# A change to a kernel

A Trainium2 kernel in raw Bass. Each change is traced through the code before it is run; then its result is given, and at the end why.

## The inputs

From the reference program:

~~~python
D_MODEL = 1024
BATCH = 1
SEQ = 1024
DEPTH = 1
HEAD_DIM = 64
ATTN_HEADS = 8
ATTN_W = ATTN_HEADS * HEAD_DIM
CONV_W = 256
MEM_HEADS = 4
MEM_W = MEM_HEADS * HEAD_DIM
MIX_W = ATTN_W + CONV_W + MEM_W
N_MEM = 256
DILATED_PATTERNS = ((128, 1), (512, 4), (2048, 16))
ROPE_THETA = 500000.0
ROT_DIM = HEAD_DIM // 4
CONV_K = 31
FFN_CONV_K = 3
D_FF = 2816
IN_COLS = 3 * ATTN_W + 2 * CONV_W + MEM_W
SPLITS = (ATTN_W, 2 * ATTN_W, 3 * ATTN_W, 3 * ATTN_W + 2 * CONV_W)
NORM_EPS = 1e-6
NEG_INF = -1e30
GRID_W = 64
CTX_LEN = 256
ROPE_THETA_2 = 10000.0
F32 = jnp.float32
A_HEADS = 4
A_QK = HEAD_DIM
A_V = 2 * HEAD_DIM
A_QBLOCK = 128
B_HEADS = 4
B_DK = HEAD_DIM // 2
B_DV = HEAD_DIM
B_GATE_RANK = 16
B_GATE_TAU = 16.0
B_CHUNK = 64
C_HEADS = 4
C_DH = HEAD_DIM
NA_ROWS = 8
NA_COLS = 16
A_WIDTH = A_HEADS * A_V
B_WIDTH = B_HEADS * B_DV
C_WIDTH = C_HEADS * C_DH
MIX_WIDTH = A_WIDTH + B_WIDTH + C_WIDTH
IN_WIDTH = sum(IN_SIZES)
N_GROUPS = 4
EXPERTS_PER_GROUP = 8
TOP_K = 2
def setup_inputs(seed=0):
    out = dict(first_inputs(seed))
    for name, value in second_inputs(seed + 1).items():
        if name != "x":
            out[name + "_2"] = value
    return out
def setup_inputs(seed=0):
    import zlib
    import numpy as np
    out = dict(_drawn_inputs(seed))
    spreads = {}
    factors = {'mix_norm_g': 5.757,
     'mem_norm_g': 8.0,
     'q_norm_g': 8.0,
     'k_norm_g': 8.0,
     'mq_norm_g': 8.0,
     'mk_norm_g': 8.0,
     'conv_dw_b': 4.134,
     'conv_ln_g': 5.199,
     'conv_ln_b': 6.263,
     'ffn_norm_g': 3.53,
     'ffn_dw_b': 3.458,
     'b_mod_2': 2.802,
     'norm1_g_2': 8.0,
     'norm2_g_2': 5.651,
     'diff_lambda_2': 4.728,
     'diff_sub_g_2': 43.133,
     'gla_w_decay_2': 3.892,
     'gla_b_decay_2': 8.0,
     'gla_norm_g_2': 8.0,
     'na_rel_bias_2': 64.0,
     'b_router_group_2': 8.0,
     'b_router_expert_2': 27.761,
     'final_g_2': 8.823}
    for name, (base, spread) in spreads.items():
        noise = np.random.default_rng([zlib.crc32(name.encode()), seed]).standard_normal(out[name].shape)
        drawn = base * np.exp(spread * noise) if base else spread * noise
        out[name] = jnp.asarray(drawn.astype(out[name].dtype))
    for name, factor in factors.items():
        out[name] = (out[name] * factor).astype(out[name].dtype)
    return out
~~~

## The kernel

This version passes the check below. Parts that the changes do not touch are left out, as marked.

~~~python
from contextlib import ExitStack
import numpy as np
import concourse.bass as bass
from concourse import mybir
F32 = mybir.dt.float32
I32 = mybir.dt.int32
U32 = mybir.dt.uint32
U8 = mybir.dt.uint8
ACT = mybir.ActivationFunctionType
ALU = mybir.AluOpType
AX = mybir.AxisListType
P = 128
T = 1024
D = 1024
KD = D // P
NMEM = 256
NCTX = 256
FF = 2816
KF = FF // P
# ... lines 20 to 25 stand in the diff
class Phase:
    def __init__(self, nc, tag):
        self.nc, self.tag, self.ctx, self.sems = nc, tag, ExitStack(), []
    def __enter__(self):
        return self
    def __exit__(self, *e):
        self.nc.clear_and_free_semaphores(self.sems)
        self.nc.all_engine_barrier(sem_only=True)
        return self.ctx.__exit__(*e)
    def sb(self, name, shape, dt=F32):
        return self.ctx.enter_context(self.nc.sbuf_tensor(f"{self.tag}_{name}", shape, dt))
    def ps(self, name, shape, dt=F32):
        return self.ctx.enter_context(self.nc.psum_tensor(f"{self.tag}_{name}", shape, dt))
    def sem(self, name):
        self.sems.append(self.nc.alloc_semaphore(f"{self.tag}_{name}"))
        return self.sems[-1]
class Steps:
    def __init__(self, eng, sem):
        self.eng, self.sem, self.n, self.i, self.k = eng, sem, 0, None, 0
# ... lines 45 to 63 left out
class Weights:
    def __init__(self, nc, sb, tag, w_dram, K, count, first=0):
# ... lines 66 to 68 left out
        self.ready = [nc.alloc_semaphore(f"{tag}_w_ready{u}") for u in range(self.R)]
# ... lines 70 to 81 left out
        for dst, src, sem in self.copies:
            sp.dma_start(dst, src).then_inc(sem, 16)
def attention(nc, tag, cst, pairs, q, keys, v, KT, diff=None, scratch=None, ahead=None):
# ... lines 85 to 102 left out
    with Phase(nc, tag) as ph:
# ... lines 104 to 122 left out
        s_ready, max_ready, p_ready, d_ready = (ph.sem(s) for s in ("s_ready", "max_ready", "p_ready", "d_ready"))
        t_ready, t_free, o_ready, o_free, step = (ph.sem(s) for s in ("t_ready", "t_free", "o_ready", "o_free", "step"))
        half_done = ph.sem("half_done") if packed else None
        with nc.Block() as block:
# ... lines 127 to 131 left out
            def _(pe):
# ... lines 133 to 150 left out
                def turn(i, which):
                    for g in which:
                        group, j = groups[g], i * ng + g
                        if g == 0 or (diff is None and group[0][0] != groups[g - 1][0][0]):
                            pe.wait_ge(d_ready, i + 1)
# ... lines 156 to 161 left out
                def values(j, part=0, of=1):
                    m = j // 2
                    if part == 0:
                        pe.wait_ge(t_free, (4 * j + 4) * ng)
                        if j >= PO:
                            pe.wait_ge(o_free, j - PO + 1)
                    o = o_banks[j % PO]
                    for x in range(seen):
                        if not part * seen < (x + 1) * of <= (part + 1) * seen:
                            continue
                        for u in range(heads):
                            M = P // heads
                            mm = nc.tensor.matmul(o[M * u:M * u + M, :], v[:, x, m * P + M * u:m * P + M * u + M],
                                                  probT[j % PT][:, u, x, :], start=(x == 0), stop=(x == seen - 1))
                    if part == of - 1:
                        mm.then_inc(o_ready, 1)
# ... lines 178 to 256 left out
def dilated_attention(nc, din, cst, pairs, q, k, v, y_dram, y_filled):
# ... lines 258 to 262 left out
    with Phase(nc, "a1") as ph:
# ... lines 264 to 281 left out
        with nc.Block() as block:
# ... lines 283 to 295 left out
            def _(pe):
# ... lines 297 to 325 left out
                def values(j, part=0, of=1):
                    m, half = j // 2, j % 2
                    if part == 0:
                        pe.wait_ge(t_free, 8 * j + 8)
                        if j == 0:
                            pe.wait_ge(vc_in, 16 * 16)
                        if j >= 2:
                            pe.wait_ge(o_free, j - 1)
                    for y, (kind, a, b) in enumerate(parts):
                        if not part * len(parts) <= y * of < (part + 1) * len(parts):
                            continue
                        for u in range(2):
                            mine = probT[:, j % PT, u].rearrange("p t n -> p (t n)").rearrange("p (x n) -> p x n", n=P)
                            o = o_ps[64 * u:64 * u + 64, j % 2, :]
                            f = slice(m * P + 64 * u, m * P + 64 * u + 64)
                            if kind == "class":
                                lhsT, rhs = vc[:, a, b, f], mine[:, 2 + b:16:4, 32 * a:32 * a + 32]
                                o = o.rearrange("p (t n) -> p t n", t=4)[:, :, 32 * a:32 * a + 32]
                            else:
                                first, end = max(4 * a - 3, 0), min(4 * a + 1, 14)
                                lhsT, rhs = v[:, (4 * half + a) % tiles, f], mine[:, first:end:3, :]
                                o = o[:, max(a - 1, 0) * P:min(a + 1, 4) * P]
                            mm = nc.tensor.matmul(o, lhsT, rhs, start=(y == 0), stop=(y == len(parts) - 1))
                    if part == of - 1:
                        mm.then_inc(o_ready, 1)
# ... lines 351 to 430 left out
def near_attention(nc, din, cst, q, k, kx, v2, vn, bias, bias_in, scratch, ahead, other, other_den, gain):
# ... lines 432 to 439 left out
    with Phase(nc, "an") as ph:
# ... lines 441 to 455 left out
        with nc.Block() as block:
# ... lines 457 to 474 left out
            def _(pe):
# ... lines 476 to 504 left out
                def values(j, part=0, of=1):
                    m, R = j // 2, j % 2
                    if part == 0:
                        pe.wait_ge(t_free, 12 * j + 12)
                        if j == 0:
                            pe.wait_ge(vn_in, 16 * 16)
                        if j >= 1:
                            pe.wait_ge(o_free, j)
                    for y, (kind, a, b) in enumerate(parts):
                        if not part * len(parts) <= y * of < (part + 1) * len(parts):
                            continue
                        for u in range(2):
                            o, f = o_ps[64 * u:64 * u + 64, :], slice(m * P + 64 * u, m * P + 64 * u + 64)
                            if kind == "ctx":
                                lhsT, rhs = v[:, TT + b, f], probT[:, j % PT, u, :, a * P:(a + 1) * P]
                            else:
                                lhsT = vn[:, 4 * (a // 2) + R + b, 256 * (a % 2) + f.start:256 * (a % 2) + f.stop]
                                rhs = probT[:, j % PT, u, a, b * P:(b + 1) * P]
                                o = o[:, a * P:(a + 1) * P]
                            mm = nc.tensor.matmul(o, lhsT, rhs, start=(y == 0), stop=(y == len(parts) - 1))
                    if part == of - 1:
                        mm.then_inc(o_ready, 1)
# ... lines 527 to 659 left out
def front(nc, din, cst, pack, vec, vecs, n, proj, conv, km, v, vm, big20, spare):
# ... lines 661 to 673 left out
    with Phase(nc, tag) as ph:
# ... lines 675 to 697 left out
        acc = ph.ps("acc", [P, 2, T])
# ... lines 699 to 707 left out
        product_done, copied, added, weights_added, tokens_added = (ph.sem(x) for x in (
# ... lines 709 to 748 left out
        with nc.Block() as block:
# ... lines 750 to 809 left out
            def _(pe):
# ... lines 811 to 857 left out
                def rows(j):
                    kind, t = tiles[j]
# ... lines 860 to 968 left out
            def _(act):
# ... lines 970 to 994 left out
                def keep_rows(j):
                    kind, t = tiles[j]
# ... lines 997 to 1082 left out
            def _(dve):
                st = Steps(dve, step)
                V = nc.vector
                def keep(j):
                    kind, c = tiles[j]
# ... lines 1088 to 1170 left out
                B11, B12, B21, B22 = b11, b12, b21, b22
                t1, t2, t3, t4 = (token_sums_of[x] for x in ("t1", "t2", "t3", "t4"))
                def weight_sum(p, name):
                    a11, a12, a21, a22, s1 = (quarter(p, x) for x in ("a11", "a12", "a21", "a22", "s1"))
# ... lines 1175 to 1193 left out
                def assemble(p, step_):
# ... lines 1195 to 1198 left out
                    def add(out, old, kind):
                        dve.wait_ge(product_done, before + KINDS.index(kind) + 1)
                        V.tensor_tensor(out, old, bank(before + KINDS.index(kind)), ALU.add).then_inc(added, 1)
# ... lines 1202 to 1274 left out
                V.tensor_tensor(t1, B12, B11, ALU.subtract).then_inc(tokens_added, 1)
                dve.wait_ge(tokens_added, 1)
                V.tensor_tensor(t2, B22, t1, ALU.subtract).then_inc(tokens_added, 1)
                V.tensor_tensor(t3, B22, B12, ALU.subtract).then_inc(tokens_added, 1)
# ... lines 1279 to 1318 left out
                dve.sem_inc(S_free, 1)
# ... lines 1320 to 1324 left out
                for c in range(2):
                    V.scalar_tensor_tensor(out=conv[:, c, :], in0=conv[:, c, :], scalar=vecs["ln_g"][:, c:c + 1],
                                           in1=ssum[:], op0=ALU.mult, op1=ALU.mult).then_inc(ln_done, 1)
                norm("m", 1)
                invert("km")
                rope(1)
                norm("km", 0)
                norm("km", 1)
def mid(nc, din, vecs, cst, h, hidden, po, V, w_down, down_ready, x_back, h_dram, h_back):
    tag = "fm"
    W = KD * 2 * P
    n_po, n_up = KD, KF
    items = [("po", j) for j in range(n_po)] + [("f", 0, 0), ("tok",), ("f", 0, 1), ("rstd",)]
    pos = {x: p for p, x in enumerate(items)}
    by_act = [x[0] in ("tok", "rstd") for x in items]
    with Phase(nc, tag) as ph:
        low = V[:, KF * P:KF * P + 4 * T].rearrange("p (k t) -> p k t", k=4)
# ... lines 1342 to 1347 left out
        wp, wp_ready = po.w, po.ready
        ph.sems += wp_ready
        flat = wp[:].rearrange("p r k n -> p (r k n)")
        mixed = [hidden[:, 4:8, :], hidden[:, 12:16, :]]
        po_B = [[x[:, :, y * BANK:(y + 1) * BANK] for y in range(2)] for x in mixed]
        po_T = [hidden[:, x:x + 2, :].rearrange("p a (b n) -> p (a b) n", b=2) for x in (8, 10, 16, 18)]
        po_S = [[hidden[:, 2 * x + y // 2, y % 2 * BANK:(y % 2 + 1) * BANK].rearrange("p (k n) -> p k n", k=4) for y in range(4)]
                for x in range(2)]
        po_P = [hidden[:, 20, x * BANK:(x + 1) * BANK] for x in range(2)]
        po_U = [hidden[:, 21, x * BANK:(x + 1) * BANK] for x in range(2)]
        first_half, last_half = slice(0, BANK), slice(BANK, T)
        raw = flat[:, 0:2 * T].rearrange("p (s t) -> p s t", s=2)
        y = flat[:, 2 * T:4 * T].rearrange("p (s t) -> p s t", s=2)
        diag = flat[:, 0:T].rearrange("p (t n) -> p t n", t=TT)
        ring = ph.ps("ring", [P, 4, T])
        banks = ring[:].rearrange("p r (a n) -> p (r a) n", a=2)
        B = [[x[:, :, y * BANK:(y + 1) * BANK] for y in range(2)] for x in (low, high[:])]
        tsum = [h[:, 2 * a:2 * a + 2, :].rearrange("p a (b n) -> p (a b) n", b=2) for a in range(4)]
        p1, u2 = (low[:, k, BANK:2 * BANK] for k in range(2))
        end = KF * P + 4 * T
        wsum = [[V[:, a * BANK:(a + 1) * BANK] for a in range(4)],
                [low[:, 2, BANK:2 * BANK], V[:, 4 * BANK:5 * BANK], low[:, 3, BANK:2 * BANK], V[:, end:end + BANK]]]
        wsum = [[x.rearrange("p (k n) -> p k n", k=4) for x in row] for row in wsum]
        up_ready = [ph.sem("up_ready0"), ph.sem("up_ready1")]
        done, dve_kept, act_kept, scaled, squared, sum_added, tok_ready, tok_inverted, rstd_ready, step = (ph.sem(s) for s in (
            "done", "dve_kept", "act_kept", "scaled", "squared", "sum_added", "tok_ready", "tok_inverted", "rstd_ready", "step"))
        middle, conved, silu_done, hid_done = (ph.sem(s) for s in ("middle", "conved", "silu_done", "hid_done"))
# ... lines 1375 to 1384 left out
        def product_done(i, j):
            return 2 + 7 * (i - 1) + j + 1
# ... lines 1387 to 1395 left out
        def wait_product_kept(eng, i, j):
            if j == 0:
                eng.wait_ge(p1_kept, i)
            else:
                eng.wait_ge(product_kept, 6 * (i - 1) + j)
        with nc.Block() as block:
            @block.sync
            def _(sp):
                def load_up(i):
                    if i == 1:
                        sp.wait_ge(sum_added, KD)
                    if i >= 2:
                        sp.wait_ge(hid_done, i - 1)
# ... lines 1409 to 1412 left out
                    sp.dma_start(wp[:, j % 4], din["w_out"][j].rearrange("p (k n) -> p k n", k=KD)).then_inc(wp_ready[j % 4], 16)
                for k in range(KD):
                    sp.wait_ge(dve_kept, k + 1)
# ... lines 1416 to 1424 stand in the diff
            def _(pe):
                def begin(x):
# ... lines 1427 to 1477 left out
                for i in range(1, n_up):
# ... lines 1479 to 1482 left out
                    for j, (wj, bj) in enumerate(products):
                        q = 7 * (i - 1) + j
                        if q >= 8:
                            wait_product_kept(pe, *divmod(q - 8 + 7, 7))
# ... lines 1487 to 1490 left out
                            if i == 1:
                                pe.wait_ge(tsum_ready, 1)
# ... lines 1493 to 1498 stand in the diff
                    act.wait_ge(po_done, 7 * m + 1)
                    nc.scalar.activation(po_P[m % 2], po_bank(m, 0), ACT.Copy).then_inc(po_first, 1)
# ... lines 1501 to 1514 left out
                for i in range(n_up):
                    taps = up[:, i % 2, W:W + 8]
                    if i:
                        act.wait_ge(done, product_done(i, 0))
# ... lines 1519 to 1521 left out
                    for s in range(2):
                        if i:
                            act.wait_ge(raw_ready, 2 * (i - 1) + s + 1)
                        else:
                            wait_kept(act, pos["f", i, s])
                        if i:
                            act.wait_ge(hid_done, i)
# ... lines 1529 to 1534 left out
            def _(dve):
                st = Steps(dve, step)
                V_ = nc.vector
                def add_square(k):
                    dve.wait_ge(squared, k + 1)
                    if k == 0:
                        dve.sem_inc(sum_added, 1)
# ... lines 1542 to 1558 left out
                dve.wait_ge(x_back, 16)
                u, v = po_U
                for m in range(n_po // 2):
# ... lines 1562 to 1581 left out
                    dve.sem_inc(dve_kept, 1)
                    V_.tensor_scalar(n[ca], h[:, ca, :], vecs["ffn_g"][:, ca:ca + 1], None, ALU.mult).then_inc(scaled, 1)
                    st.done(V_.tensor_tensor(h21, h21, v, ALU.add))
                    kept(V_.tensor_tensor(h21, h21, of(6), ALU.subtract), 7)
                    dve.sem_inc(dve_kept, 1)
                    V_.tensor_scalar(n[cb], h[:, cb, :], vecs["ffn_g"][:, cb:cb + 1], None, ALU.mult).then_inc(scaled, 1)
# ... lines 1588 to 1602 left out
                def weight_sums(i):
                    s1, s2, s3, s4 = wsum[i % 2]
                    dve.wait_ge(up_ready[i % 2], 16 * (i // 2 + 1))
                    if i > 2:
                        dve.wait_ge(done, product_done(i - 2, 6))
# ... lines 1608 to 1611 left out
                def assemble(i):
                    first, last = slice(0, BANK), slice(BANK, T)
                    def add(out, j, other, op=ALU.add):
                        dve.wait_ge(done, product_done(i, j))
# ... lines 1616 to 1632 left out
                for i in range(n_up):
# ... lines 1634 to 1636 left out
                    for s in range(2):
# ... lines 1638 to 1647 left out
                                                        scalar=taps[:, 4 * s + 2:4 * s + 3], in1=y[:, s, 0:T - 1],
                                                        op0=ALU.mult, op1=ALU.add))
                        if s == 0:
# ... lines 1651 to 1656 stand in the diff
    neg_lam, sub_g = lam_out
    TR = TT + 2
    LOW = 7
    n_pair, n_mod = KD // 2, 6 * KD
    down = [(kind, m) for m in range(n_pair) for kind in ("a11", "s1", "s4", "a12")] + [("s2", m) for m in range(n_pair)]
    down += [("a22", 0)] + [("s3", m) for m in range(n_pair)] + [("a22", m) for m in range(1, n_pair)]
    at_down = {x: i for i, x in enumerate(down)}
    n_down = len(down)
# ... lines 1665 to 1674 left out
    pos = {x: p for p, x in enumerate(prods)}
    by_dve = [x[0] == "s" and x[2] > 0 for x in prods]
    first_r = pos["r", 0, 0]
    NR = 6
# ... lines 1679 to 1683 left out
    with Phase(nc, tag) as ph:
# ... lines 1685 to 1695 left out
        wd = [V[:, u * DQ:(u + 1) * DQ] for u in range(5)] + [flat[:, 2 * D:2 * D + DQ]]
        B11, B12, B21, B22 = (hidden[:, y * KH:(y + 1) * KH, x * BANK:(x + 1) * BANK] for y in range(2) for x in range(2))
# ... lines 1698 to 1703 left out
        spare = hidden[:, KF - 1, BANK:T]
        csum, cdiag = spare[:, 0:NCTX], spare[:, NCTX:2 * NCTX].rearrange("p (t n) -> p t n", t=2)
        wr = [x.rearrange("p r t -> p (r t)").rearrange("p (k n) -> p k n", k=KD) for x in (early[:], tail[:])]
        cos, sin = c_rows[:, 0, :], c_rows[:, 1, :]
        partner = sq
        nctx = vr[:, 0:TT, :].rearrange("p t n -> p (t n)").rearrange("p (k t) -> p k t", k=KD)
        acc = ph.ps("acc", [P, 2, 3 * BANK])
        banks = acc[:].rearrange("p s (a n) -> p (s a) n", a=3)
# ... lines 1712 to 1719 stand in the diff
        q_ready = [ph.sem(f"q_ready{u}") for u in range(4)]
        r_ready = [[ph.sem(f"r_ready{c}_{k}") for k in range(KD)] for c in range(2)]
        h_stored = ph.sem("h_stored")
# ... lines 1723 to 1737 left out
        def wait_tile(eng, c):
            if c in (8, 9):
                wait_kept(eng, pos["h", c, 0])
# ... lines 1741 to 1749 stand in the diff
            return 2 + m % 2, m // 2 + 1
        def loaded(eng, slot, nth):
            eng.wait_ge(d_ready[slot], 16 * nth)
        with nc.Block() as block:
            @block.sync
            def _(sp):
                def load_down(slot, tile, half):
                    sp.dma_start(wd[slot], din["w_down"][tile][:, half * DQ:(half + 1) * DQ]).then_inc(d_ready[slot], 16)
                def after(kind, m):
                    sp.wait_ge(down_done, at_down[kind, m] + 1)
# ... lines 1760 to 1762 left out
                def swap(y):
                    c = turned[y]
                    wait_tile(sp, c)
                    if y >= 2:
                        sp.wait_ge(swap_free, y - 1)
# ... lines 1768 to 1774 stand in the diff
                load_down(3, 2, 1)
                for m in range(n_pair):
                    after("s1", m)
                    sp.wait_ge(s14_ready, 2 * m + 2)
                    if m + 1 < n_pair:
                        load_down(1, 2 * m + 3, 1)
                    else:
                        load_down(1, 0, 0)
                    after("s4", m)
                    if m + 1 < n_pair:
                        load_down(4, 2 * m + 3, 0)
                    if m + 2 < n_pair:
                        load_down(a11_slot(m)[0], 2 * m + 4, 0)
# ... lines 1788 to 1832 left out
                sp.wait_ge(down_done, n_down)
                sp.dma_start(nctx, din["ctx"]).then_inc(ctx_in, 16)
                sp.wait_ge(prod_done, pos["h", 9, 0] + 1)
# ... lines 1836 to 1859 left out
            def _(pe):
                def begin(x):
                    p = pos[x]
                    if p >= NR:
                        wait_kept(pe, p - NR)
                    else:
                        pe.wait_ge(added, n_down + p - NR + 1)
                    return bank(x)
                def token_sums(x):
# ... lines 1869 to 1871 left out
                    for t in range(4):
                        mm = nc.tensor.matmul(X[:, x, t:t + 1], ssum[:, (4 * x + t) * P:(4 * x + t + 1) * P], cst["ones"][:, 0:1],
                                              start=True, stop=True)
                    mm.then_inc(tok_ready, 1)
                def spread_half(x):
                    pe.wait_ge(tok_inverted, 2 - x)
                    nc.tensor.matmul(X[:, x, :], cst["ones"], diag[:, 4 * x:4 * x + 4, :].rearrange("p t n -> p (t n)"),
                                     start=True, stop=True).then_inc(spread, 1)
                def down_product(kind, m, weights, src):
                    q = at_down[kind, m]
                    if q >= NR:
                        pe.wait_ge(added, q - NR + 1)
                    for k in range(KH):
# ... lines 1885 to 1911 stand in the diff
                loaded(pe, 2, 6)
                down_product("a22", 1, wd[2], B12)
                token_sums(1)
                loaded(pe, 4, 8)
                down_product("a22", 2, wd[4], B12)
                spread_half(1)
                loaded(pe, 0, 7)
                down_product("a22", 3, wd[0], B12)
# ... lines 1920 to 1994 left out
            def _(act):
                def square(e, x0, x1, tile, sem):
# ... lines 1997 to 1999 left out
                    act.dma_start(h_dram[:, tile, x0:x1], h[:, tile, x0:x1]).then_inc(sem, 16)
# ... lines 2001 to 2004 left out
                def shift(x):
                    for k in range(KD):
                        act.wait_ge(scaled, KD * (1 - x) + k + 1)
                        hx = h[:, k, x * BANK:(x + 1) * BANK]
                        nc.scalar.activation(hx, hx, ACT.Identity, bias=mod[:, k, 0:1]).then_inc(normed, 1)
                def keep_half(c, x):
                    act.wait_ge(prod_done, pos["h", c, x] + 1)
                    nc.scalar.activation(pr[:, c, x * BANK:(x + 1) * BANK], bank(("h", c, x)), ACT.Copy).then_inc(act_kept, 1)
                def keep_first(m):
                    act.wait_ge(prod_done, pos["s", m, 0] + 1)
                    nc.scalar.activation(pr[:, pairs[m][1], 0:BANK], bank(("s", m, 0)), ACT.Copy).then_inc(act_kept, 1)
                def keep_context(c):
                    act.wait_ge(prod_done, pos["c", c] + 1)
                    nc.scalar.activation(pc[:, c, :], bank(("c", c))[:, 0:NCTX], ACT.Copy).then_inc(act_kept, 1)
# ... lines 2019 to 2026 left out
                for u, (m, a) in enumerate(units):
                    act.wait_ge(multiplied, u + 1)
                    nc.scalar.activation(prod[:, u % 2, :], prod[:, u % 2, :], ACT.Copy,
                                         accum_out=mod[:, m:m + 1, a]).then_inc(summed, 1)
                    if (m, a + 1) not in units and m + 4 < n_mod:
                        act.dma_start(thin_w[m % 4], din["w_mod"][m + 4]).then_inc(thin_in[m % 4], 16)
                    if u == 8:
                        act.wait_ge(lam_sum, 1)
                        nc.scalar.activation(lam[:], X[:, 0, 0:2], ACT.Exp).then_inc(lam_exp, 1)
                for m in range(n_pair):
                    act.wait_ge(added, at_down["s2", m] + 1)
                    square(m, 0, T, 2 * m, h_stored)
                act.wait_ge(added, at_down["s3", 0] + 1)
                square(4, 0, T, 1, h_stored)
                for x in (1, 0):
                    for m in range(1, n_pair):
                        act.wait_ge(added, at_down["s3" if x else "a22", m] + 1)
# ... lines 2044 to 2054 left out
                nc.scalar.activation(ctok[:], X[:, 0, 0:2], ACT.Sqrt, bias=cst["eps"], scale=1.0 / D).then_inc(tok_root, 1)
# ... lines 2056 to 2081 left out
            def _(dve):
# ... lines 2083 to 2092 left out
                def sums_1_4(m):
                    a11, a12 = a11_slot(m), a12_slot(m)
                    loaded(dve, 4, m + 1)
                    loaded(dve, 1, m + 1)
                    V_.tensor_tensor(wd[1], wd[4], wd[1], ALU.add).then_inc(s14_ready, 1)
# ... lines 2098 to 2101 left out
                    V_.tensor_tensor(wd[4], wd[a12[0]], wd[4], ALU.subtract).then_inc(s14_ready, 1)
                def sum_2(m):
# ... lines 2104 to 2108 left out
                    V_.tensor_tensor(wd[w21], wd[w21], wd[w11], ALU.subtract).then_inc(s2_ready, 1)
                def sum_3(m):
# ... lines 2111 to 2113 left out
                    V_.tensor_tensor(wd[w11], wd[w11], wd[w21], ALU.subtract).then_inc(s3_ready, 1)
                def add(kind, m):
                    q = at_down[kind, m]
                    dve.wait_ge(down_done, q + 1)
# ... lines 2118 to 2132 left out
                def normalize(x):
# ... lines 2134 to 2140 left out
                    for k in range(KD):
# ... lines 2142 to 2146 left out
                        V_.scalar_tensor_tensor(out=hx, in0=hx, scalar=a1[:, k:k + 1], in1=X[:, x, :], op0=ALU.mult,
                                                op1=ALU.mult).then_inc(scaled, 1)
                l = vecs["lam"]
# ... lines 2150 to 2156 stand in the diff
                for m in range(n_pair):
                    thin(16 * m, 4)
                    add("a11", m)
# ... lines 2160 to 2164 left out
                    if m == n_pair - 1:
                        dve.wait_ge(down_done, at_down["s4", m] + 1)
                        V_.tensor_tensor(B22, B22, B12, ALU.subtract).then_inc(turned_b, 1)
                    add("s4", m)
                    thin(16 * m + 12, 4)
                    if m + 1 < n_pair:
# ... lines 2171 to 2177 stand in the diff
                sum_2(2)
                add("s2", 1)
                sum_2(3)
                add("s2", 2)
# ... lines 2182 to 2188 stand in the diff
                add_square(2)
                sum_3(2)
                add("a22", 0)
# ... lines 2192 to 2195 left out
                for a in range(2):
                    st.done(V_.tensor_tensor(mod[:, 0:2 * KD, a], mod[:, 0:2 * KD, a], vecs["b_mod"][:, 0:2 * KD], ALU.add))
                for o, a in ((a1, 0), (ac, 1)):
                    V_.scalar_tensor_tensor(out=o, in0=mod[:, KD:2 * KD, a], scalar=1.0, in1=vecs["g1"], op0=ALU.add,
# ... lines 2200 to 2231 left out
                def weight_sums(m):
# ... lines 2233 to 2236 left out
                    if m >= 2:
                        dve.wait_ge(prod_done, pos["s", m - 2, 5] + 1)
# ... lines 2239 to 2242 left out
                def assemble(m):
# ... lines 2244 to 2248 left out
                    def of(j):
                        dve.wait_ge(prod_done, pos["s", m, j] + 1)
                        return bank(("s", m, j))
                    wait_kept(dve, pos["s", m, 0])
# ... lines 2253 to 2261 left out
                def turn(y):
# ... lines 2263 to 2267 left out
                    dve.sem_inc(swap_free, 1)
                weight_sums(0)
                dve.wait_ge(c_squared, 1)
                V_.tensor_reduce(csum, csq.rearrange("p (k t) -> p t k", k=KD), AX.X, ALU.add).then_inc(c_summed, 1)
# ... lines 2272 to 2302 left out
def gla_and_out(nc, tag, cst, vecs, din, h, h_dram, gate2, others, w, dec_in, wb, xb, pr, pc, rows, V):
# ... lines 2304 to 2312 left out
    with Phase(nc, tag) as ph:
# ... lines 2314 to 2319 left out
        wd = pc[:, 3, :].rearrange("p (d n) -> p d n", d=2)
# ... lines 2321 to 2326 left out
        ps = ph.ps("ps", [P, 8, BANK])
        z_ps = ps[:, 0:6, :].rearrange("p a n -> p (a n)").rearrange("p (d n) -> p d n", d=2)
        ring = [ps[:, 2 * x:2 * x + 2, :] for x in range(2)]
# ... lines 2330 to 2339 left out
        z_ready, read, log_ready, step, own = (ph.sem(s) for s in ("z_ready", "read", "log_ready", "step", "own"))
# ... lines 2341 to 2356 left out
        with nc.Block() as block:
# ... lines 2358 to 2376 left out
            def _(pe):
# ... lines 2378 to 2390 left out
                def unit(n, u):
# ... lines 2392 to 2398 left out
                    X, Y = (q, k) if n == 0 else (pairs[n % 3][:, 0, :], pairs[n % 3][:, 1, :])
# ... lines 2400 to 2550 left out
            def _(dve):
# ... lines 2552 to 2567 left out
                def arguments(n):
# ... lines 2569 to 2572 left out
                    X, Y = (pairs[n % 3][:, x, :].rearrange(half, h=2, m=m) for x in range(2))
# ... lines 2574 to 2683 left out
def route(nc, tag, cst, vecs, din, h, mixed, wb, big, V, mod, a2, r, h2_dram, wu, u_ready, xb, x_ready):
    def m(j):
        return mod[:, j * KD:(j + 1) * KD, 0]
    NR = 7
    n = KD
    with Phase(nc, tag) as ph:
# ... lines 2690 to 2714 left out
        acc = ph.ps("acc", [P, 2, T])
# ... lines 2716 to 2724 left out
        done, half_done, added, squared, sum_added, logits_ready, logits_kept, logits_turned, summed, rooted, rstd_ready = (ph.sem(s) for s in (
            "done", "half_done", "added", "squared", "sum_added", "logits_ready", "logits_kept", "logits_turned", "summed", "rooted", "rstd_ready"))
# ... lines 2727 to 2818 left out
                nc.tensor.matmul(pre_ps, cst["before"], both.rearrange("p t e -> p (t e)"), start=True, stop=False)
# ... lines 2820 to 3010 left out
def experts(nc, tag, cst, din, r, ids, h2_dram, y_dram, y_filled, wu, u_ready, xb, x_ready, y_rows, f, got, y, hid, a2, shift):
    H = 512
    KH = H // P
    PARTS = 2
    with Phase(nc, tag) as ph:
        ph.sems += u_ready + x_ready
        wd = ph.sb("wd", [P, 2, KH, D])
# ... lines 3018 to 3025 left out
        d_ready = [ph.sem("d_ready0"), ph.sem("d_ready1")]
# ... lines 3027 to 3034 left out
        with nc.Block() as block:
            @block.sync
            def _(sp):
# ... lines 3038 to 3044 left out
                def load_down(i, u, block):
                    e = expert_of(sp, r, block)
                    sp.wait_ge(y_done, i * 2 + (u + 1))
                    sp.dma_start(wd[:, u].rearrange("p k n -> p (k n)"), din["w_edown"][bass.ds(e, 1)].rearrange(
                        "a p n -> (a p) n")).then_inc(d_ready[u], 16)
# ... lines 3050 to 3328 left out
def second_block(nc, din, cst, vecs, h, mod, neg_lam, sub_g, pr, pc, v2, vr, o2_first):
    with ExitStack() as ctx:
            def sb(name, shape, dt=F32):
                return ctx.enter_context(nc.sbuf_tensor(name, shape, dt))
            diff_den = sb("diff_den", [P, 4 * TT, 2])
            bias = ctx.enter_context(nc.sbuf_tensor("near_bias", [P, 2, 2, 5 * P], F32))
            bias_in = [ctx.enter_context(nc.semaphore(f"near_in{b}")) for b in range(2)]
# ... lines 3336 to 3341 left out
def experts_block(nc, din, cst, vecs, h, h_dram, mod, a2, big, pc, vr, V, w_o2, dec_in, y_dram, y_filled, out, stack):
    with ExitStack() as outer:
        def keep(name, shape, dt=F32):
            return outer.enter_context(nc.sbuf_tensor(name, shape, dt))
# ... lines 3346 to 3354 left out
        u_ready = [nc.alloc_semaphore(f"{half}_ready{u}") for half in ("gate", "up") for u in range(2)]
        x_ready = [nc.alloc_semaphore("x_ready0"), nc.alloc_semaphore("x_ready1")]
        f = big[:, 0:16, :].rearrange("p (t a) n -> p t a n", a=2)
        got = [nc.alloc_semaphore(f"got{t}") for t in range(TT)]
        with nc.sbuf_tensor("wb", [P, KD, 2 * P], F32) as wb:
# ... lines 3360 to 3372 left out
    before = np.triu(np.ones((P, P)), 1).astype(f)
# ... lines 3374 to 3399 left out
def program(nc, din, out, upto=99):
    small, tables = constants()
    with ExitStack() as ctx:
        def sb(name, shape, dt=F32):
            return ctx.enter_context(nc.sbuf_tensor(name, shape, dt))
        width = sum(a.shape[1] for a in small.values())
        pack = sb("pack", [P, width])
        cst, o = {}, 0
# ... lines 3408 to 3411 left out
        vecs, o = {}, 0
        for name, n in VECS:
            vecs[name] = vec[:, o:o + n]
            o += n
        h = sb("h", [P, KD, T])
# ... lines 3417 to 3423 stand in the diff
        with ExitStack() as stack:
            def inner(name, shape, dt=F32):
                return stack.enter_context(nc.sbuf_tensor(name, shape, dt))
            big = inner("big", [P, KF, T])
            proj, conv = big[:, 0:14, :], big[:, 14:16, :]
            v = big[:, 16:20, :].rearrange("p a n -> p (a n)").rearrange("p (t n) -> p t n", t=TT)
            km = big[:, 20, 0:512].rearrange("p (a n) -> p a n", a=2)
            vm = big[:, 20, 512:1024].rearrange("p (a n) -> p a n", a=2)
            front(nc, din, cst, pack, vec, vecs, h, proj, conv, km, v, vm, big[:, 20, :], big[:, 21, :])
# ... lines 3433 to 3436 left out
            with ExitStack() as short:
                w_po = Weights(nc, lambda name, shape: short.enter_context(nc.sbuf_tensor(name, shape, F32)), "po",
                               din["w_out"], KD, KD)
                x_again = Loads([(h[:], din["x"], x_back)], w_po)
                attention(nc, "am", cst, 2, proj[:, 12:14, :], [(km, NMEM)], vm, NMEM // P, ahead=x_again)
                mid(nc, din, vecs, cst, h, big, w_po, V, V[:, 0:KF * P], down_ready, x_back, h_dram, h_back)
            if upto == 2:
                return
            flat = big[:].rearrange("p a n -> p (a n)")
            pr = big[:, 0:17, :]
            pc = flat[:, 17 * T:19 * T].rearrange("p (a n) -> p a n", a=8)
            vr = flat[:, 19 * T:19 * T + (TT + 2) * 256].rearrange("p (t n) -> p t n", n=256)
            v2 = V[:].rearrange("p (t n) -> p t n", n=768)
            down_and_in(nc, din, vecs, cst, h, big, V, down_ready, mod, (a1[:], ac[:], a2[:], shc[:]), (neg_lam[:], sub_g[:]), pr, pc,
                        v2, vr, h_dram, h_back)
            if upto == 3:
                return
            w_o2 = [flat[:, 17 * T:17 * T + 6 * P].rearrange("p (k n) -> p k n", n=P), h[:, KD - 1, T - 6 * P:T].rearrange("p (k n) -> p k n", n=P)]
            w_o2_ready = [nc.alloc_semaphore(f"o2_w_ready{u}") for u in range(4)]
            dec_in = nc.alloc_semaphore("dec_in")
            w_dec = flat[:, 17 * T + 6 * P:18 * T].rearrange("p (d n) -> p d n", d=2)
            o2_first = Loads([(w_dec, din["w_dec"], dec_in)] + [(w_o2[u], din["w_out2a"][u].rearrange("p (k n) -> p k n", n=P), w_o2_ready[u]) for u in range(2)])
            second_block(nc, din, cst, vecs, h, mod, neg_lam, sub_g[:], pr, pc, v2, vr, o2_first)
            experts_block(nc, din, cst, vecs, h, h_dram, mod, a2[:], big, pc, vr, V, (w_o2, w_o2_ready), dec_in, y_dram, y_filled, out, stack)
# ... lines 3461 to 3464 left out
def lay_out(x):
# ... lines 3466 to 3474 left out
    v = {"mix_g": col(x["mix_norm_g"][0]), "mem_g": col(x["mem_norm_g"][0]), "ffn_g": col(x["ffn_norm_g"][0]),
         "q_g": np.stack([np.tile(x[g][0], 2) for g, m in (("q_norm_g", 4), ("k_norm_g", 4), ("mq_norm_g", 2))
                          for _ in range(m)], axis=1),
         "mk_g": np.stack([np.tile(x["mk_norm_g"][0], 2)] * 2, axis=1),
# ... lines 3479 to 3494 left out
def more(x, d, v, tables, col, wtiles, wrows):
# ... lines 3496 to 3541 left out
    v.update({"g1": col(x["norm1_g_2"][0]),
              "g2": col(x["norm2_g_2"][0]), "b_mod": col(x["b_mod_2"][0]), "lam": lam,
              "sub_g": np.stack([x["diff_sub_g_2"][0]] * 4, axis=1),
              "gla_g": np.stack([np.tile(x["gla_norm_g_2"][0], 2)] * 2, axis=1),
# ... lines 3546 to 3552 left out
    din = {k: nc.dram_tensor(f"in_{k}", a.shape, mybir.dt.from_np(a.dtype), kind="ExternalInput").ap()
           for k, a in arrays.items()}
# ... lines 3555 to 3559 left out
~~~

## The check

Each version is built for the chip and then run in the instruction-level simulator with its race detector on. The run must end, and the outputs must be finite and agree with the reference within bounds. A version can fail by a data race, a semaphore race, a deadlock, NaN or inf, wrong values, a read of memory that it has not written, or a refusal by the build. The simulator fills memory that was never written with NaN and refuses most reads of bytes that still belong to an earlier tile.

## Change 1, to the kernel above

~~~diff
--- before.py
+++ after.py
@@ -20,6 +20,7 @@
 KH = KF // 2
 DQ = KH * P
 BANK = 512
+FIRST_DOWN = 3
 EPS = 1e-6
 NEG = -1e30
 SCALE = 64.0 ** -0.5
@@ -1416,9 +1417,12 @@
                     sp.dma_start(h_dram[:, k, :], h[:, k, :]).then_inc(h_stored, 16)
                 for i in range(1, n_up):
                     load_up(i)
+                sp.wait_ge(done, product_done(n_up - 2, 6))
+                sp.dma_start(w_down[:, 0:DQ], din["w_down"][0][:, 0:DQ]).then_inc(down_ready[0], 16)
                 sp.wait_ge(done, product_done(n_up - 1, 2))
-                sp.dma_start(w_down[:, 0:DQ], din["w_down"][0][:, 0:DQ]).then_inc(down_ready[0], 16)
                 sp.dma_start(w_down[:, DQ:2 * DQ], din["w_down"][1][:, DQ:2 * DQ]).then_inc(down_ready[1], 16)
+                sp.wait_ge(done, product_done(n_up - 1, 5))
+                sp.dma_start(V[:, 4 * DQ:5 * DQ], din["w_down"][1][:, 0:DQ]).then_inc(down_ready[4], 16)
                 sp.wait_ge(done, product_done(n_up - 1, 6))
                 sp.dma_start(h[:], h_dram).then_inc(h_back, 16)
             @block.tensor
@@ -1493,6 +1497,14 @@
                         for k in range(4):
                             mm = nc.tensor.matmul(bank(i, j), wj[:, k, :], bj[:, k, :], start=(k == 0), stop=(k == 3))
                         mm.then_inc(done, 1)
+                q = 7 * (n_up - 1)
+                assert q % 8 == FIRST_DOWN
+                wait_product_kept(pe, *divmod(q - 8 + 7, 7))
+                pe.wait_ge(down_ready[0], 16)
+                pe.wait_ge(hid_done, KH)
+                for k in range(KH):
+                    nc.tensor.matmul(banks[:, FIRST_DOWN, :], w_down[:, k * P:(k + 1) * P], hidden[:, k, 0:BANK], start=(k == 0),
+                                     stop=(k == KH - 1))
             @block.scalar
             def _(act):
                 def keep_first(m):
@@ -1651,6 +1663,9 @@
                             dve.sem_inc(conved, 1)
                     dve.wait_ge(silu_done, i + 1)
                     V_.tensor_tensor(hidden[:, i, :], y[:, 0, :], y[:, 1, :], ALU.mult).then_inc(hid_done, 1)
+                    if i >= KH:
+                        k = i - KH
+                        V_.tensor_tensor(hidden[:, k, last_half], hidden[:, k, last_half], hidden[:, k, first_half], ALU.subtract)
 def down_and_in(nc, din, vecs, cst, h, hidden, V, down_ready, mod, gains, lam_out, pr, pc, v2, vr, h_dram, h_back):
     tag = "dn"
     a1, ac, a2, shc = gains
@@ -1712,8 +1727,8 @@
         X = ph.ps("X", [P, 2, BANK])
         c_in, trig_in, ctx_in = (ph.sem(s) for s in ("c_in", "trig_in", "ctx_in"))
         thin_in = [ph.sem(f"thin_in{g}") for g in range(4)]
-        d_ready = down_ready + [ph.sem(f"d_ready{u}") for u in range(2, 6)]
-        ph.sems += down_ready
+        d_ready = [down_ready[u] if u in down_ready else ph.sem(f"d_ready{u}") for u in range(6)]
+        ph.sems += down_ready.values()
         down_done, added, turned_b, s14_ready, s2_ready, s3_ready = (ph.sem(s) for s in (
             "down_done", "added", "turned_b", "s14_ready", "s2_ready", "s3_ready"))
         lam_prod, lam_sum, lam_exp = (ph.sem(s) for s in ("lam_prod", "lam_sum", "lam_exp"))
@@ -1741,9 +1756,9 @@
             else:
                 wait_kept(eng, pos["s", next(m for m, pair in enumerate(pairs) if c in pair), 6])
         def bank(x):
-            return banks[:, (n_down + pos[x]) % NR, :]
+            return banks[:, (n_down + pos[x] + FIRST_DOWN) % NR, :]
         def down_bank(kind, m):
-            return banks[:, at_down[kind, m] % NR, :]
+            return banks[:, (at_down[kind, m] + FIRST_DOWN) % NR, :]
         def a11_slot(m):
             return (0, 5)[m % 2], m // 2 + 1
         def a12_slot(m):
@@ -1768,7 +1783,6 @@
                     for b in range(0, P, 32):
                         sp.dma_start(partner[b:b + 16, y % 2, :], pr[b + 16:b + 32, c, :]).then_inc(swapped[y % 2], 16)
                         sp.dma_start(partner[b + 16:b + 32, y % 2, :], pr[b:b + 16, c, :]).then_inc(swapped[y % 2], 16)
-                load_down(4, 1, 0)
                 load_down(2, 0, 1)
                 sp.dma_start(c_rows.rearrange("p a n -> p (a n)"), din["c"].partition_broadcast(P)).then_inc(c_in, 16)
                 load_down(5, 2, 0)
@@ -1885,27 +1899,28 @@
                         mm = nc.tensor.matmul(down_bank(kind, m), weights[:, k * P:(k + 1) * P], src[:, k, :], start=(k == 0),
                                               stop=(k == KH - 1))
                     mm.then_inc(down_done, 1)
+                pe.sem_inc(down_done, 1)
                 for m in range(n_pair):
-                    loaded(pe, *a11_slot(m))
-                    down_product("a11", m, wd[a11_slot(m)[0]], B11)
-                    if m == 0:
+                    if m:
+                        loaded(pe, *a11_slot(m))
+                        down_product("a11", m, wd[a11_slot(m)[0]], B11)
+                    else:
                         pe.wait_ge(lam_prod, 1)
                         nc.tensor.matmul(X[:, 0, 0:2], cst["ones"], lam[:], start=True, stop=True).then_inc(lam_sum, 1)
-                        pe.wait_ge(turned_b, 1)
                     pe.wait_ge(s14_ready, 2 * m + 1)
                     down_product("s1", m, wd[1], B12)
                     pe.wait_ge(s14_ready, 2 * m + 2)
                     down_product("s4", m, wd[4], B22)
                     loaded(pe, *a12_slot(m))
                     down_product("a12", m, wd[a12_slot(m)[0]], B21)
-                pe.wait_ge(turned_b, 2)
+                pe.wait_ge(turned_b, 1)
                 for m in range(n_pair):
                     pe.wait_ge(s2_ready, m + 1)
                     down_product("s2", m, wd[(0, 5)[m % 2]], B22)
-                pe.wait_ge(turned_b, 3)
+                pe.wait_ge(turned_b, 2)
                 loaded(pe, 2, 5)
                 down_product("a22", 0, wd[2], B12)
-                pe.wait_ge(turned_b, 4)
+                pe.wait_ge(turned_b, 3)
                 for m in range(n_pair):
                     pe.wait_ge(s3_ready, m + 1)
                     down_product("s3", m, wd[(1, 4, 5, 1)[m]], B22)
@@ -2150,7 +2165,6 @@
                 V_.tensor_tensor(lam[:, 0:1], l[:, 0:1], l[:, 1:2], ALU.mult)
                 V_.tensor_tensor(lam[:, 1:2], l[:, 2:3], l[:, 3:4], ALU.mult).then_inc(lam_prod, 1)
                 V_.tensor_scalar(sub_g, vecs["sub_g"], 0.8, None, ALU.mult)
-                V_.tensor_tensor(B12, B12, B11, ALU.subtract).then_inc(turned_b, 1)
                 sums_1_4(0)
                 dve.wait_ge(h_back, 16)
                 dve.wait_ge(c_done, 1)
@@ -2171,7 +2185,7 @@
                         sums_1_4(m + 1)
                     add("a12", m)
                 sum_2(1)
-                dve.wait_ge(turned_b, 2)
+                dve.wait_ge(turned_b, 1)
                 V_.tensor_tensor(B12, B22, B21, ALU.subtract).then_inc(turned_b, 1)
                 add("s2", 0)
                 dve.sem_inc(sum_added, 1)
@@ -2182,7 +2196,7 @@
                 add_square(1)
                 sum_3(0)
                 sum_3(1)
-                dve.wait_ge(turned_b, 3)
+                dve.wait_ge(turned_b, 2)
                 dve.wait_ge(down_done, at_down["s2", 3] + 1)
                 V_.tensor_tensor(B22, B22, B11, ALU.subtract).then_inc(turned_b, 1)
                 add("s2", 3)
@@ -3417,7 +3431,7 @@
         y_dram = nc.dram_tensor("y_dram", (NB * BR, T), F32).ap()
         h_dram = nc.dram_tensor("h_dram", (P, KD, T), F32).ap()
         y_filled, x_back, h_back = (nc.alloc_semaphore(x) for x in ("y_filled", "x_back", "h_back"))
-        down_ready = [nc.alloc_semaphore("down_ready0"), nc.alloc_semaphore("down_ready1")]
+        down_ready = {u: nc.alloc_semaphore(f"down_ready{u}") for u in (0, 1, 4)}
         mod = sb("mod", [P, 6 * KD, 2])
         neg_lam, sub_g = sb("neg_lam", [P, 1]), sb("sub_g", [P, 4])
         a1, ac, a2, shc = (sb(x, [P, KD]) for x in ("a1", "ac", "a2", "shc"))
~~~

### Trace

1. Hunks, in order.
- Constant `FIRST_DOWN = 3`.
- `mid`, sync: the slot 0 load `w_down[:, 0:DQ]` moves up to `product_done(n_up - 2, 6)`. The slot 1 load keeps its wait. A slot 4 load `V[:, 4 * DQ:5 * DQ]` is added after `product_done(n_up - 1, 5)`, on `down_ready[4]`.
- `mid`, PE: eleven matmuls into `banks[:, 3, :]` from slot 0 and `hidden[:, k, 0:BANK]`, with no increment.
- `mid`, DVE: for i >= 11, an in-place subtraction on `hidden[:, i - 11, last_half]`.
- `down_and_in`: `d_ready` is built from a dict, both bank formulas shift by 3, `load_down(4, 1, 0)` is removed, product a11/0 becomes `pe.sem_inc(down_done, 1)`, and the first `turned_b` increment goes, with each wait value lowered.
- `program`: `down_ready` is a dict over 0, 1, 4.

2. Early slot 0 load. DQ = 11 * 128 = 1408, so it writes V columns 0..1407. `wsum[0]` covers columns 0..2047 and `wsum[1]` has `V[:, 4 * BANK:5 * BANK]` = 2048..2559, two halves of `low`, and 6912..7423. Can tile sums still live in 0..1407? `wsum[i % 2]` puts i = 20 in `wsum[0]` and i = 21 in `wsum[1]`. `product_done(20, 6)` = 2 + 133 + 7 = 142, so every product of i = 20 has finished. There is no i = 22 to rewrite the set. `p1` and `u2` lie at 3328..3839 and 4352..4863. The columns are free.

3. Slot 1 load: columns 1408..2815, touching `wsum[1][1]`. It still waits for `product_done(n_up - 1, 2)`, as in the earlier version.

4. Slot 4 load: columns 5632..7039. `low` starts at 2816, so low 2 is 4864..5887 and low 3 is 5888..6911. The range meets `wsum[1][0]` (5376..5887), the first half of low 3 (part of B11), `wsum[1][2]` (6400..6911) and the start of `wsum[1][3]` (6912..7423). Does product 6 of i = 21 still read one of these? The wait covers products 0 to 5. The `products` tuple stands in omitted lines, so the operand of product 6 cannot be checked. If it is a raw up-weight quarter times a sum in `h`, the load is clean. The h reload does wait for product 6, which fits a last product reading `tsum`. This stays an open risk.

5. Early product, bank. q = 7 * 21 = 147 and 147 % 8 = 3, so the assert holds. By the same rotation, i = 21 uses q = 140..146, banks 4, 5, 6, 7, 0, 1, 2. Bank 3 last held q = 139. `divmod(139 + 7, 7)` = (20, 6), so PE waits `product_kept` >= 6 * 19 + 6 = 120, exactly the sixth kept count of i = 20. The old content has been read before the overwrite, so no bank conflict follows there.

6. Early product, operands. `pe.wait_ge(down_ready[0], 16)` covers the full DMA count; the Trainium skill says in its DMA page that only the full 16 means the data has landed. `pe.wait_ge(hid_done, KH)` covers tiles 0..10. The matmuls read columns 0..511 of them; the new DVE op writes columns 512..1023. Disjoint. The output is 512 fp32, one bank, with start at k = 0 and stop at k = 10. Legal.

7. Deadlock in `mid`? Sync issues slot 0 after done >= 142, which PE reaches before i = 21. Its last `load_up(21)` waits for `hid_done` 20, tiles 0..19, which needs only earlier products. The early product follows all of PE's products and needs `product_kept` 120, `down_ready[0]` 16 and `hid_done` 11, none of which waits for it. No cycle.

8. New DVE op. i = 11 gives k = 0, i = 16 gives k = 5, i = 21 gives k = 10: all eleven tiles of B12, each once. Here B12 is `hidden[:, 0:11, 512:1024]` and B11 the first half, so the value equals the removed `B12 - B11`. Is the read of tile k after its write on the same engine ordered? Tile k increments `hid_done`; ACT waits `hid_done` >= i before the next tile's work and DVE then waits `silu_done` >= i + 1. Eleven trips later the write is covered. No other engine is shown reading the last half in this stage.

9. End of phase. Neither the matmul group nor the final subtraction (k = 10) has an increment. Is either possibly in flight when `down_and_in` starts? For the matmul group the ordering has to come from the end of the Block. The inner code of the Block is not printed, so this rests on its barrier being a completion barrier.

10. `pe.sem_inc(down_done, 1)`. The Trainium skill, on PSUM, warns that an increment by the sequencer does not signal completion of a matmul before it. Here the matmul lies in the earlier Block, so step 9's barrier carries the order, not this increment. It precedes s1/0's increment on the PE queue, so `down_done` >= 1 is met by it and later counts keep `at_down + 1`.

11. PSUM across names. `ring` is [P, 4, T], 16 KiB, all eight banks; its bank 3 is at byte 6144. `acc` is [P, 2, 3 * BANK], viewed as six banks; bank 3 also starts at byte 6144 within it. `acc` is printed before `X`, and `ring` has been released, so both start at bank 0 unless an omitted line allocates first. 6 + 2 banks fill PSUM, so a third tensor before `acc` cannot fit. The DVE read in `add("a11", 0)` gets bank (0 + 3) % 6 = 3, the bytes PE wrote. They were written under `mid`'s name, not `acc`'s. In raw Bass the release and allocation printed emit no instruction that refills memory; the bytes are written and finite. An ownership check by name would refuse it, a residual risk.

12. Bank rotation. q = 0, 1, 2, 3 use banks 3, 4, 5, 0; reuse is at q - 6 and waits `added` >= q - 5. n_down = 16 + 4 + 1 + 4 + 3 = 28, and `bank` adds the same 3, so the handover waits `added` >= n_down + p - 5 match the same banks. A constant shift preserves every distance.

13. `turned_b`. Remaining increments: B22 - B12 (1), B12 = B22 - B21 (2), B22 - B11 (3). Waits: PE before s2 is 1, before a22/0 is 2, before s3 is 3; DVE before rewriting B12 is 1, before rewriting B22 is 2. Each old number is one lower. The removed PE wait before s1 guarded B12 - B11, now finished in `mid`.

14. Slots and semaphores. Slot 4 holds tile 1, half 0, as the removed load did, and `loaded(dve, 4, 1)` needs 16 on `down_ready[4]`, reached once. Slot 0 has 16 from `mid`, so nth = 2 still needs 32. Its reload follows s4/0, after the early product. `ph.sems += down_ready.values()` extends a list with an iterable; none of the three is in `mid`'s cleared list. The `lam` matmul keeps its `lam_prod` wait.

15. Weighing. Counts, banks, slot contents and arithmetic agree. The riskiest new access is the DVE read of `acc` bank 3, written by PE as `ring` bank 3: the assert and the `product_kept` wait settle the bank, the Block end settles the order. Next is the slot 4 load beside product 6. No printed line shows a fault, so a pass is forecast, with those two as reservations.

Verdict before the run: it passes the check (chance of passing: 72 in 100).

### Result

The version read memory that it had not written, or went out of bounds.

~~~text
RuntimeError: Attempt to read data for psum tensor dn_acc (id: 10) accessed memory that's potentially conflicting with
  - fm_ring (line 39, 
~~~

## Trying a fix

Step 11 found it: the read is of `dn_acc` (id: 10), while its bank 3 still belongs to `fm_ring`, allocated at line 39 by `Phase.ps`. A repair must keep one PSUM tensor alive from the early product in `mid` to `add("a11", 0)`.

~~~diff
--- before.py
+++ after.py
@@ -1332,5 +1332,5 @@
                 norm("km", 0)
                 norm("km", 1)
-def mid(nc, din, vecs, cst, h, hidden, po, V, w_down, down_ready, x_back, h_dram, h_back):
+def mid(nc, din, vecs, cst, h, hidden, po, V, w_down, down_ready, x_back, h_dram, h_back, ring):
     tag = "fm"
     W = KD * 2 * P
@@ -1361,5 +1361,4 @@
         y = flat[:, 2 * T:4 * T].rearrange("p (s t) -> p s t", s=2)
         diag = flat[:, 0:T].rearrange("p (t n) -> p t n", t=TT)
-        ring = ph.ps("ring", [P, 4, T])
         banks = ring[:].rearrange("p r (a n) -> p (r a) n", a=2)
         B = [[x[:, :, y * BANK:(y + 1) * BANK] for y in range(2)] for x in (low, high[:])]
@@ -1667,5 +1666,5 @@
                         k = i - KH
                         V_.tensor_tensor(hidden[:, k, last_half], hidden[:, k, last_half], hidden[:, k, first_half], ALU.subtract)
-def down_and_in(nc, din, vecs, cst, h, hidden, V, down_ready, mod, gains, lam_out, pr, pc, v2, vr, h_dram, h_back):
+def down_and_in(nc, din, vecs, cst, h, hidden, V, down_ready, mod, gains, lam_out, pr, pc, v2, vr, h_dram, h_back, ring):
     tag = "dn"
     a1, ac, a2, shc = gains
@@ -1723,7 +1722,8 @@
         partner = sq
         nctx = vr[:, 0:TT, :].rearrange("p t n -> p (t n)").rearrange("p (k t) -> p k t", k=KD)
-        acc = ph.ps("acc", [P, 2, 3 * BANK])
-        banks = acc[:].rearrange("p s (a n) -> p (s a) n", a=3)
-        X = ph.ps("X", [P, 2, BANK])
+        psum_flat = ring[:].rearrange("p r n -> p (r n)")
+        acc = psum_flat[:, 0:6 * BANK].rearrange("p (s n) -> p s n", s=2)
+        banks = psum_flat[:, 0:6 * BANK].rearrange("p (b n) -> p b n", n=BANK)
+        X = psum_flat[:, 6 * BANK:8 * BANK].rearrange("p (s n) -> p s n", s=2)
         c_in, trig_in, ctx_in = (ph.sem(s) for s in ("c_in", "trig_in", "ctx_in"))
         thin_in = [ph.sem(f"thin_in{g}") for g in range(4)]
@@ -3454,5 +3454,7 @@
                 x_again = Loads([(h[:], din["x"], x_back)], w_po)
                 attention(nc, "am", cst, 2, proj[:, 12:14, :], [(km, NMEM)], vm, NMEM // P, ahead=x_again)
-                mid(nc, din, vecs, cst, h, big, w_po, V, V[:, 0:KF * P], down_ready, x_back, h_dram, h_back)
+                psum_stack = stack.enter_context(ExitStack())
+                ring = psum_stack.enter_context(nc.psum_tensor("fm_ring", [P, 4, T], F32))
+                mid(nc, din, vecs, cst, h, big, w_po, V, V[:, 0:KF * P], down_ready, x_back, h_dram, h_back, ring)
             if upto == 2:
                 return
@@ -3463,5 +3465,6 @@
             v2 = V[:].rearrange("p (t n) -> p t n", n=768)
             down_and_in(nc, din, vecs, cst, h, big, V, down_ready, mod, (a1[:], ac[:], a2[:], shc[:]), (neg_lam[:], sub_g[:]), pr, pc,
-                        v2, vr, h_dram, h_back)
+                        v2, vr, h_dram, h_back, ring)
+            psum_stack.close()
             if upto == 3:
                 return
~~~

The early product and its reader now use one live tensor, so bank 3 changes no owner. It has eight banks: six for `acc`, two for `X`, and nothing else fits beside them before or after. It opens after `attention` and closes before `second_block`. Risks: left-out lines may need `X` or `acc` as a tensor rather than a view, the PSUM release crosses the release of `short`, and the slot 4 load beside product 6 remains unproved. These weigh moderately. Chance of passing: 77 in 100.

The patched version passed the check.

The run confirms that one tensor held across both stages removes the refused read, and that the views for `acc` and `X` work; it was not run on a chip. The patch removes the ownership conflict, keeps the early product and adds no wait; it gives up separate PSUM allocation per stage. By the bank placement of step 11, the same matmuls write and the same reads take the same banks in the same order as before, so it changes which tensor owns the bytes and quiets the check; it does not change what the printed instructions do. "A repair must keep one PSUM tensor alive" is too strong: a copy to SBUF inside `mid` would also serve. That `add("a11", 0)` is the reader rests partly on left-out lines. The slot 4 load was not tested alone.

## Why change 1 failed

The rule comes from the stated check: most reads of bytes still belonging to an earlier tile are refused. Before the change, the matmuls of a11/0 wrote their bank (bank 0 there) under the same tensor that was then read.

On a chip this is likely the checker's objection only: the Trainium skill's PSUM page states that nothing resets data within a process, and no printed instruction writes bank 3 in between. The order of the last matmul before the read rests on the unprinted Block end.

The trace in hindsight. Step 11 found the exact access, then went wrong by closing it with "the bytes are written and finite" and leaving ownership as "a residual risk". The stated check refuses such a read, and the printed `ph.ps("ring", [P, 4, T])`, `ph.ps("acc", [P, 2, 3 * BANK])` and `return self.ctx.__exit__(*e)` show two tensors with a release between them. That was decisive before the run. Step 15 repeated the error by letting the assert and the Block end settle a question of ownership.

Step 3 is incomplete: columns 1408..2815 also meet `wsum[0]` in 1408..2047, which is idle after i = 20, since `product_done(n_up - 1, 2)` is 145, beyond 142. The counts of steps 2, 5 and 12 hold on recount. The slot 4 load of step 4 is unchanged in the patched version, and the check reported nothing there.

To carry over. When a change moves a producer into an earlier phase and leaves its consumer in a later one, check that a single allocation spans both, or that the value is copied out before the first allocation is released. Matching bank numbers across a released and a newly allocated PSUM tensor do not satisfy this checker.
